# A change to a kernel

A Trainium2 kernel in raw Bass. Each change is traced through the code before it is run; then its result is given, and at the end why.

## The inputs

From the reference program:

~~~python
D_MODEL = 1024
BATCH = 1
SEQ = 256
DEPTH = 1
FOURIER_GROUPS = 4
FOURIER_GROUP_DIM = 128
D_FOURIER = FOURIER_GROUPS * FOURIER_GROUP_DIM
D_CONV = D_MODEL
CONV_WIDTH = 3
N_BRANCHES = 2
D_IN_PROJ = D_FOURIER + 3 * D_CONV + N_BRANCHES * D_MODEL
N_EXPERTS = 16
EC_CAPACITY = 2
D_EXPERT = 2048
N_MOD = 6
RMS_EPS = 1e-6
PLE_DIM = 256
HEAD_DIM = 64
DIFF_HEADS = 4
DIFF_QK = 2 * HEAD_DIM
DIFF_V = 2 * HEAD_DIM
DIFF_WIDTH = DIFF_HEADS * DIFF_V
DIL_HEADS = 8
DIL_WIDTH = DIL_HEADS * HEAD_DIM
DIL_PATTERNS = ((128, 1), (512, 4), (2048, 16))
MIX_WIDTH = DIFF_WIDTH + DIL_WIDTH
Q_BLOCK = 128
NORM_EPS = 1e-6
MASK_VALUE = -1e30
IN_SPLIT_SIZES = (
    DIFF_HEADS * DIFF_QK,
    DIFF_HEADS * DIFF_QK,
    DIFF_WIDTH,
    DIL_WIDTH,
    DIL_WIDTH,
    DIL_WIDTH,
    MIX_WIDTH,
)
IN_WIDTH = sum(IN_SPLIT_SIZES)
IN_SPLIT_IDX = tuple(int(v) for v in np.cumsum(IN_SPLIT_SIZES)[:-1])
_drawn_inputs = setup_inputs
def setup_inputs(seed=0):
    out = dict(first_inputs(seed))
    for name, value in second_inputs(seed + 1).items():
        if name != "x":
            out[name + "_2"] = value
    return out
def setup_inputs(seed=0):
    import zlib
    import numpy as np
    out = dict(_drawn_inputs(seed))
    spreads = {}
    factors = {'b_ada': 2.724,
     'g_norm_mix': 6.513,
     'b_gate': 8.0,
     'g_norm_moe': 8.0,
     'b_router': 8.0,
     'g_final': 2.761,
     'mix_norm_g_2': 4.783,
     'diff_q_norm_g_2': 8.0,
     'diff_k_norm_g_2': 8.0,
     'lambda_q1_2': 4.313,
     'lambda_k1_2': 3.138,
     'lambda_k2_2': 2.794,
     'diff_sub_norm_g_2': 8.0,
     'dil_q_norm_g_2': 8.0,
     'dil_k_norm_g_2': 8.0,
     'ple_norm_g_2': 8.0}
    for name, (base, spread) in spreads.items():
        noise = np.random.default_rng([zlib.crc32(name.encode()), seed]).standard_normal(out[name].shape)
        drawn = base * np.exp(spread * noise) if base else spread * noise
        out[name] = __import__('jax').numpy.asarray(drawn.astype(out[name].dtype))
    for name, factor in factors.items():
        out[name] = (out[name] * factor).astype(out[name].dtype)
    return out
~~~

## The kernel

This version passes the check below. Parts that the changes do not touch are left out, as marked.

~~~python
from contextlib import ExitStack
import numpy as np
import concourse.bass as bass
from concourse import mybir
F32 = mybir.dt.float32
F32R = mybir.dt.float32r
ALU = mybir.AluOpType
ACT = mybir.ActivationFunctionType
AX = mybir.AxisListType
P = 128
SEQ, D = 256, 1024
TT = SEQ // P
KD = D // P
BANK = 512
DF = 512
FG = DF // P
NE, CAP, DE = 16, 32, 2048
SLOT = 2048
# ... lines 19 to 24 left out
HALF = BANK // 2
FREQ = SEQ // 2 + 1
HEAD_SLOTS = ADA0 + WIN + ADA1 + ADA2 + WF + WCO + WO
EXPERT_SLOTS = 24
HEAD_PARTS, HEAD_RING = 4, RING - 4
# ... lines 30 to 33 left out
C_C, C_GMIX, C_BADA, C_GMOE, C_MIX2, C_PLE, C_BGATE, C_CONV = 0, 8, 16, 64, 72, 80, 88, 104
EARLY = 64
# ... lines 36 to 52 left out
    bias = np.stack(diff + dil, 1)
    return {n: np.ascontiguousarray(v, dtype=np.float32) for n, v in
            dict(dft_seq=dft_seq, dft_group=dft_group, small=small, bias=bias).items()}
HEAD_UNITS = [("fourier_in", 2), ("v0", 2), ("c0", 2), ("seq01", 0), ("seq23", 0), ("v1", 2),
              ("group", 0), ("b0", 2), ("c1", 2), ("b1", 2), ("ga0", 2), ("ga1", 2), ("ya0", 1), ("ya1", 1),
# ... lines 58 to 64 stand in the diff
              ("turn_cat0", 0), ("pv_dil1", 0), ("turn_cat1", 0)]
SCORES_AFTER = {"scale_row": 0, "k_dil": 1, "turn_w1": 2, "turn_e0b": 3}
ROWS_UNITS = ("fourier_in", "q_diff", "k_diff", "v_diff", "q_dil", "k_dil", "v_dil")
ADA_PER_UNIT = {6: 2, 7: 2, 8: 2, 9: 1, 10: 1, 11: 1, 12: 2, 13: 1, 14: 1, 15: 2, 16: 1}
ADA_ORDER = iter([(b, k) for b in (1, 2) for k in range(KD)])
ADA_BEFORE = {u: [next(ADA_ORDER) for _ in range(n)] for u, n in ADA_PER_UNIT.items()}
IN_CHUNK = {"fourier_in": 0, "v0": 1, "v1": 2, "b0": 3, "b1": 4, "c0": 5, "c1": 6, "ga0": 7, "ga1": 8, "gb0": 9, "gb1": 10}
IN2_CHUNK = {"q_diff": 0, "k_diff": 1, "v_diff": 2, "q_dil": 3, "k_dil": 4, "v_dil": 5, "z0": 6, "z1": 7}
WO_COLUMNS = (0, 2, 1, 3)
# ... lines 74 to 76 left out
def build(nc, t, out):
    ctx = ExitStack()
    with ctx:
        def sem(name):
            return ctx.enter_context(nc.semaphore(name))
# ... lines 82 to 84 left out
        psum = ctx.enter_context(nc.psum_tensor("psum", [P, 8, BANK], F32))
# ... lines 86 to 92 left out
        def shaped(ap, **dims):
            names = list(dims)
            return ap.rearrange(f"p ({' '.join(names)}) -> p {' '.join(names)}", **dims)
# ... lines 96 to 98 left out
        xr = shaped(xr_flat, t=TT, d=D)
# ... lines 100 to 103 left out
        ident, slot_no = small[:, 0:P], small[:, P:P + CAP]
        ones = own(P)
        col = own(P)
# ... lines 107 to 109 left out
        spare_root = own(1)
        c_act = own(KD)
        mod_t = own(48)
        mod_a = own(2 * KD)
        quad_shift, quad_scale = mod_t[:, 0:KD], mod_t[:, KD:2 * KD]
        quad_col = [col[:, at:at + KD] for at in (C_C, C_BADA + Q_GATE_M, C_BADA + Q_GATE_F)]
        stat = shaped(own(5 * 4 * TT), n=5, c=4, t=TT)
# ... lines 117 to 138 left out
        c_rep = shaped(area(0, 256), k=KD, r=32)
# ... lines 140 to 149 left out
        vec3 = area(2568, 2 * P)
        vec4 = area(2824, 4 * P)
        vec1, vec2, sig_c = area(3336, P), area(9736, P), area(3464, KD)
# ... lines 153 to 196 left out
        def pairwise(rows, k):
            return rows.rearrange("q (m p j) -> q m p j", p=P, j=2)[:, k // 2, :, k % 2]
        def quadwise(rows, j):
            return rows.rearrange("q (p j) -> q p j", j=4)[:, :, j]
        def bank(b, **dims):
            return shaped(psum[:, b, :], **dims) if dims else psum[:, b, :]
        x_loaded, tables_loaded, vec_loaded, lam_loaded = (sem(n) for n in ("x_loaded", "tables_loaded", "vec_loaded", "lam_loaded"))
# ... lines 204 to 206 left out
        step_kept, step_turned, step_ready = sem("step_rows_kept"), sem("step_rows_turned"), sem("step_ready")
        raw_kept, part_hi, part_lo = sem("turned_x_kept"), sem("part_hi_ready"), sem("part_lo_ready")
# ... lines 209 to 215 left out
        vec_turned, vec_ready = sem("vec_turned"), sem("vec_ready")
        sig_c_ready, c_ready = sem("sig_c_ready"), sem("c_ready")
# ... lines 218 to 221 left out
        squared, mean_ready, root_ready, scale_ready, xr_ready = (sem(n) for n in ("squared", "mean_ready", "root_ready", "scale_ready", "xr_ready"))
        norm_turned = sem("norm_turned")
# ... lines 224 to 253 left out
        def rows_of(w, cols, k0, nk):
            return w[k0 * P:(k0 + nk) * P, cols[0]:cols[1]].rearrange("(k p) n -> p k n", p=P)
        def columns(w, n, first=0):
            return [rows_of(w, ((first + i) * HALF, (first + i + 1) * HALF), 0, KD) for i in range(n)]
        def row_halves(w, chunk):
            return [rows_of(w, (chunk * BANK, (chunk + 1) * BANK), FG * i, FG) for i in range(2)]
        w_ada, w_in, w_in2 = t["w_ada"][0], t["w_in"][0], t["w_in_2"][0]
        ada = [[rows_of(w_ada, (b * SLOT, (b + 1) * SLOT), k, 1) for k in range(KD)] for b in range(3)]
        head_stream, first_slot, unit_slots = [], {}, {}
# ... lines 263 to 282 stand in the diff
        mod_slots_all = [s for slots in mod_slots.values() for s in slots]
        opening_w = [s for name in OPENING for s in unit_slots[name]]
        for u, (name, _) in enumerate(HEAD_UNITS):
            if name in OPENING:
                continue
            for b, k in ADA_BEFORE.get(u, ()):
                first_slot[f"ada{b}_{k}"] = len(head_stream)
                head_stream.append(ada[b][k])
            first_slot[name] = len(head_stream)
# ... lines 292 to 324 left out
        def place(s):
            if s < HEAD_SLOTS:
                return head_position(s)
            if s < FIRST_TAIL:
                return expert_place(s - HEAD_SLOTS)
            return TAIL_START + (s - FIRST_TAIL) % TAIL_RING
# ... lines 331 to 340 left out
        loaded = {p: sem(f"place{p}_loaded") for p in sorted({p for p, _ in landing.values()})}
        def slot_in(s, **dims):
            return shaped(ring[:, place(s), :], **dims)
        def released(e):
            return max(b for b in range(e) if expert_place(b) == expert_place(e)) + 1
        def arrived(eng, s):
            p, n = landing[s]
            eng.wait_ge(loaded[p], 16 * n)
# ... lines 349 to 353 left out
        part_before = {s: head_split[n - HEAD_PARTS] for n, s in enumerate(head_split) if n >= HEAD_PARTS}
# ... lines 355 to 418 left out
        v = shaped(room(5), t=TT, d=D)
        szt = shaped(room(6), k=KD, s=SEQ)
        block = ctx.enter_context(nc.Block())
        @block.sync
        def _(sp):
            def load_slot(s):
# ... lines 425 to 435 stand in the diff
                    sp.wait_ge(slot_used, s - HEAD_RING + 1)
                sp.dma_start(slot_in(s, k=FG, n=BANK)[:, rows, :], head_stream[s][:, rows, :]).then_inc(opening_loaded[name], 16)
            sp.dma_start(x, t["x"][0].rearrange("(t p) d -> p t d", p=P)).then_inc(x_loaded, 16)
            for st in range(STEPS):
                for slot in mod_slots[st]:
# ... lines 441 to 443 left out
            for s in range(OPENING_SLOTS, HEAD_SLOTS):
                if s == unit_slots["v1"][-1] + 1:
                    sp.dma_start(dfts, t["dft_seq"].rearrange("(t p) n -> p t n", p=P)).then_inc(dft_loaded, 16)
                    sp.dma_start(dftg, t["dft_group"]).then_inc(dft_loaded, 16)
                if s >= HEAD_RING:
                    sp.wait_ge(slot_used, s - HEAD_RING + 1)
                    sum_moved_on(sp, s - HEAD_RING)
                load_slot(s)
            def load_expert(i, e, slots):
# ... lines 453 to 457 left out
                src = w[:, first:first + 4 * k * P, :].rearrange("e (p k) n -> p (e k) n", k=4 * k)[:, e % 4 * k:(e % 4 + slots) * k, :]
# ... lines 459 to 463 left out
                sp.dma_start(shaped(to, k=slots * k, n=src.shape[2]), src).then_inc(loaded[at], 16)
            def load_first(d):
                load_expert(0, 2 * d, 2)
            for d in range(4):
                sp.wait_ge(slot_used, HEAD_SLOTS - HEAD_RING + 2 * d + 2)
# ... lines 469 to 471 left out
            sp.wait_ge(z_ready, 4)
            sp.wait_ge(gate_row_done, 4)
            for d in (PAIRS, PAIRS + 1):
                load_first(d)
            for used, d in ((2, 4), (2, 6), (4, 5), (4, 7)):
                sp.wait_ge(slot_used, HEAD_SLOTS - WO + used)
                load_first(d)
            sp.wait_ge(slot_used, HEAD_SLOTS)
            for e in (EXPERT_SLOTS - 4, EXPERT_SLOTS - 3):
                load_expert(0, e, 1)
            for e in (EXPERT_SLOTS - 2, EXPERT_SLOTS - 1):
                sp.wait_ge(slot_used, HEAD_SLOTS + released(e))
# ... lines 484 to 490 left out
            for e, n in loads_between(EXPERT_SLOTS, 2 * EXPERT_SLOTS):
                sp.wait_ge(slot_used, HEAD_SLOTS + released(e + n - 1))
                load_expert(0, e, n)
            with sp.Fori(1, NE // 2 - 1) as i:
                for e, n in loads_between(2 * EXPERT_SLOTS, 4 * EXPERT_SLOTS):
                    sp.wait_ge(slot_used, 2 * EXPERT_SLOTS * i + (HEAD_SLOTS - 2 * EXPERT_SLOTS + released(e + n - 1)))
                    load_expert(i, e, n)
            for e, n in loads_between((NE - 2) * EXPERT_SLOTS, NE * EXPERT_SLOTS - 4):
                sp.wait_ge(slot_used, HEAD_SLOTS + released(e + n - 1))
                load_expert(NE // 2 - 1, e, n)
            for e in range(NE * EXPERT_SLOTS - 4, NE * EXPERT_SLOTS):
                sp.wait_ge(slot_used, HEAD_SLOTS + released(e))
                load_expert(NE // 2 - 1, e, 1)
            for n, src in enumerate(tail_stream):
                s = FIRST_TAIL + n
                sp.wait_ge(slot_used, FIRST_TAIL - TAIL_RING + n + 1 if n < TAIL_RING else s - TAIL_RING + 1)
                if s == first_slot["q_diff"]:
                    for half, name in enumerate(OPENING[0:2]):
                        rows = slice(2 * half, 2 * half + 2)
                        sp.dma_start(slot_in(s, k=FG, n=BANK)[:, rows, :], src[:, rows, :]).then_inc(opening_loaded[name], 16)
                else:
                    sp.dma_start(slot_in(s, k=src.shape[1], n=src.shape[2]), src).then_inc(loaded[place(s)], 16)
            for c in range(3):
                sp.wait_ge(out_ready, TT * (c + 1))
                cols = slice(c * HALF, (c + 1) * HALF)
# ... lines 516 to 521 left out
        def _(pool):
            nc.gpsimd.memset(ones, 1.0).then_inc(memset_done, 1)
            nc.gpsimd.memset(cv[:, :, 0:1], 0.0).then_inc(memset_done, 1)
            nc.gpsimd.memset(cv[:, :, 257:258], 0.0).then_inc(memset_done, 1)
            for at, src in late_vectors(t):
                pool.dma_start(vec1[at:at + src.shape[0], :], src).then_inc(vec_loaded, 16)
            b_ada = t["b_ada"][0]
            for n, src in enumerate((t["g_norm_moe"][0], b_ada[Q_SHIFT_F * P:Q_SHIFT_F * P + D], b_ada[Q_SCALE_F * P:Q_SCALE_F * P + D])):
                pool.dma_start(vec3[4 * n:4 * n + 4, :], src.rearrange("(m c) -> m c", m=4)).then_inc(vec_loaded, 16)
                pool.dma_start(vec4[2 * n:2 * n + 2, :], src.rearrange("(m c) -> m c", m=2)).then_inc(vec_loaded, 16)
            for row, name in enumerate(("diff_q_norm_g_2", "diff_k_norm_g_2", "dil_q_norm_g_2", "dil_k_norm_g_2")):
                for half in range(2):
                    pool.dma_start(vec2[row:row + 1, half * DH:(half + 1) * DH], t[name]).then_inc(gain_loaded, 16)
# ... lines 535 to 544 left out
            for row, q in ((gm_row, Q_GATE_M), (gf_row, Q_GATE_F)):
                pool.dma_start(row, t["b_ada"][0, q * P:q * P + D].partition_broadcast(P)).then_inc(gate_bias_loaded, 16)
# ... lines 547 to 549 left out
            pool.dma_start(w_pp, rows_of(t["w_ple_proj_2"][0], (0, D), 0, 2)).then_inc(pp_loaded, 16)
# ... lines 551 to 554 left out
        def _(pe):
            mm = nc.tensor.matmul
# ... lines 557 to 567 left out
            def split_slot(s, **dims):
                if s == first_slot["q_diff"]:
                    pe.wait_ge(first_lo, STEPS * len(OPENING) + 1)
# ... lines 571 to 581 left out
            def half_product(s, u, i, act_parts):
                w = split_slot(s, k=FG, n=BANK)
                for j in range(2):
                    for c in range(2):
                        at = slice((2 * j + c) * P, (2 * j + c + 1) * P)
                        for kk in range(FG):
                            k = FG * i + kk
                            last = split_product(bank(head_pair(u) + j, c=2, s=SEQ)[:, c, :], [h[:, kk, at] for h in w],
                                                 [a[:, k, :] for a in act_parts], k == 0 and c == 0, k == KD - 1 and c == 1)
                    if j == 0 and i:
                        end_first(last)
                return last
            def half_products(s, u, act_parts, others=0):
# ... lines 595 to 637 stand in the diff
                for tt in range(TT):
                    for k in range(KD):
                        if await_k and tt == 0:
                            await_k(k)
# ... lines 642 to 646 left out
            def rows_product(s, u, await_pair=None):
                for i in range(2):
                    w = split_slot(s + i, k=FG, n=BANK)
                    for pair in range(2) if await_pair else (None,):
                        if await_pair:
                            await_pair(2 * i + pair)
                        for tt in range(TT):
                            for kk in (2 * pair, 2 * pair + 1) if await_pair else range(FG):
# ... lines 655 to 666 left out
            def turn_quarter(rows, q, b):
                for c in range(2):
                    for tt in range(TT):
                        to = bank(b, c=2, t=TT, m=P)[:, c, tt, :]
                        cols = slice((2 * q + c) * P, (2 * q + c + 1) * P)
                        last = nc.tensor.transpose(to, rows[:, tt, cols], ident)
                last.then_inc(norm_turned, 1)
            def sum_partitions(b, to):
                pe.wait_ge(ada_added, ada_adds_before[b, KD - 1])
                for g in range(4):
# ... lines 677 to 692 stand in the diff
                nc.tensor.transpose(psum[:, 6, (2 + st % 2) * P:(3 + st % 2) * P], step_rows, ident).then_inc(step_turned, 1)
            def turn_modulation(b, to):
                pe.wait_ge(mod_rows_ready, b)
                for c in range(4):
                    last = nc.tensor.transpose(bank(to, c=4, m=P)[:, c, :], pairwise(mod_rows[b], c), ident)
                last.then_inc(mod_turned, 1)
            def turn_quads(b, to):
                for j in range(4):
                    last = nc.tensor.transpose(bank(to, c=4, m=P)[:, j, :], quadwise(mod_rows[b], j), ident)
                last.then_inc(quad_turned, 1)
            def keep_busy(n):
                for _ in range(n):
                    mm(psum[:, 2, 0:P], ones, ones, start=True, stop=True)
            pe.wait_ge(memset_done, 1)
            keep_busy(12)
            pe.wait_ge(tables_loaded, 16)
            pe.wait_ge(c_loaded, 16)
# ... lines 710 to 740 stand in the diff
                if st + 1 < STEPS:
                    modulation(st + 1)
                    opening_columns(st, "c0", lambda: turn_step(st + 1))
                else:
                    opening_columns(st, "c0")
            for u, (name, slots) in enumerate(HEAD_UNITS):
# ... lines 747 to 754 left out
                elif name in ("seq01", "seq23"):
                    if name == "seq01":
                        pe.wait_ge(dft_loaded, 32)
                        await_read(pe, free, head_u["fourier_in"])
# ... lines 759 to 763 left out
                elif name == "group":
                    await_read(pe, free, head_u["seq23"])
                    for j in range(2):
                        for c in range(2):
                            to, g = bank(2 * (u % 2) + j, c=2, s=SEQ)[:, c, :], 2 * j + c
                            for mirrored, cols in ((False, slice(0, FREQ)), (True, slice(FREQ, SEQ))):
                                for part in range(2):
                                    half = ab[:, g, part * FREQ:(part + 1) * FREQ]
# ... lines 772 to 796 left out
            def gate_row(g, b, first):
                for n in range(2):
                    r = 32 * (first + n)
                    mm(bank(4 + 2 * g + n), ones[r:r + 1, :], mod_rows[b][r:r + 1, :], start=True, stop=True,
                       tile_position=(r, 0)).then_inc(gate_row_done, 1)
# ... lines 802 to 878 left out
            def gather(h):
                for tt in range(TT):
                    for g in range(4):
                        cols = x[:, tt, g // 2 * BANK:(g // 2 + 1) * BANK].rearrange("q (p j) -> q p j", j=4)[:, :, g % 2 * 2:g % 2 * 2 + 2]
# ... lines 883 to 999 left out
            def out_product(i):
                pe.wait_ge(yt_ready, i + 1)
                w = split_slot(first_slot["w_out"] + i, k=2, n=D)
                for n in range(2):
                    for kk in range(2):
                        k = 2 * i + kk
                        for tt in range(TT):
                            last = split_product(bank(4 + 2 * tt + n), [a[:, k, tt * P:(tt + 1) * P] for a in (ht_hi, ht_lo)],
                                                 [h[:, kk, n * BANK:(n + 1) * BANK] for h in w], k == 0, k == KD - 1)
                    if i == 3 and n == 0:
                        last.then_inc(out_half, 1)
                last.then_inc(slot_used, 1)
# ... lines 1012 to 1018 stand in the diff
                elif name in ("z0", "z1"):
                    transposed_product(first_slot[name], u, (ht_hi, ht_lo))
                elif name in IN2_CHUNK:
                    rows_product(first_slot[name], u, await_entry if u == 0 else None)
# ... lines 1023 to 1040 left out
                elif name.startswith("turn_e"):
                    a, part = int(name[6]), "ab".index(name[7])
# ... lines 1043 to 1100 left out
        def _(act):
            f = nc.scalar.activation
            count = [0]
            def link(ins):
                count[0] += 1
                ins.then_inc(act_chain, 1)
                act.wait_ge(act_chain, count[0])
            def load_vector(at, src, loaded_by):
                act.dma_start(vec1[at:at + src.shape[0], :], src).then_inc(loaded_by, 16)
# ... lines 1110 to 1114 left out
            def squares(n, wait, rows=x, unused=xr):
                for tt in range(TT):
                    wait(tt)
                    f(unused[:, tt, :], rows[:, tt, :], ACT.Square, accum_out=stat[:, n, 0, tt:tt + 1]).then_inc(squared, 1)
            def load_root():
                f(spare_root, ones[:, 0:1], ACT.Sqrt)
            def load_exp():
                f(spare_root, ones[:, 0:1], ACT.Exp)
            def half_squares(n, tt):
                cols = slice(n * BANK, (n + 1) * BANK)
                f(xr[:, tt, cols], x[:, tt, cols], ACT.Square, accum_out=half_sum[:, n, tt:tt + 1]).then_inc(squared, 1)
            def roots(n):
                act.wait_ge(mean_ready, n + 1)
                f(stat[:, n, 2, :], stat[:, n, 1, :], ACT.Sqrt).then_inc(root_ready, 1)
            def split_ahead(slots):
                for s in slots:
                    arrived(act, s)
                    if s in part_before:
                        act.wait_ge(slot_used, part_before[s] + 1)
                    f(ring_r[part_place[s]][:], ring[:, place(s), :], ACT.Copy).then_inc(hi_ready, 1)
# ... lines 1135 to 1141 left out
            def split_entry(half):
                s = first_slot["q_diff"]
                cols = slice(half * SLOT // 2, (half + 1) * SLOT // 2)
                act.wait_ge(opening_loaded[OPENING[half]], 16 * (STEPS + 1))
# ... lines 1146 to 1157 stand in the diff
            def weigh_ada(b, k):
                s = first_slot[f"ada{b}_{k}"]
                arrived(act, s)
                w = ring[:, place(s), :]
                f(w, w, ACT.Copy, scale=c_act[:, k:k + 1]).then_inc(ada_weighted, 1)
            def modulation_rows(b, from_bank):
# ... lines 1164 to 1173 stand in the diff
                act.wait_ge(slot_used, mod_slots[st][-1] + 1)
                if st:
                    act.wait_ge(step_turned, st)
# ... lines 1177 to 1202 stand in the diff
                for part, k in ADA_BEFORE.get(u + 1, ()):
                    if k == 0:
                        weigh_ada(part, k)
                if name in ("yb0", "yb1"):
                    modulation_rows(1 + int(name[2]), 4 + int(name[2]))
                if name == "fourier_in":
                    await_bank(act, "head", u, 0)
                    f(u_rows[:, 0, :], bank(b), ACT.Copy).then_inc(free[b], 1)
                elif name in ("v0", "v1"):
# ... lines 1212 to 1247 left out
            def quarter_squares(i):
                for tt in range(TT):
                    cols = slice(WO_COLUMNS[i] * HALF, (WO_COLUMNS[i] + 1) * HALF)
# ... lines 1251 to 1253 left out
                    f(squares_out[tt], x[:, tt, cols], ACT.Square, accum_out=quarter_sum[:, i, tt:tt + 1]).then_inc(squared, 1)
# ... lines 1255 to 1271 left out
            def expert(i, h):
                act.wait_ge(slot_used, 2 * EXPERT_SLOTS * i + (HEAD_SLOTS + h * EXPERT_SLOTS + 8))
                f(sig_a, bank(0), ACT.Sigmoid).then_inc(sig_ready, 1)
# ... lines 1275 to 1435 left out
            for c in range(4):
                for tt in range(TT):
# ... lines 1438 to 1441 left out
                    f(gt[:, tt, c * HALF:(c + 1) * HALF], bank(gate_bank(c, tt))[:, 0:HALF], ACT.Sigmoid,
                      scale=stat[:, 4, 3, tt:tt + 1]).then_inc(gate_sig, 1)
        @block.vector
        def _(dve):
            count = [0]
            V = nc.vector
            def link(ins):
                count[0] += 1
                ins.then_inc(dve_chain, 1)
                dve.wait_ge(dve_chain, count[0])
            sums_before = [0, 2, 2 + X_MIXED, 6 + X_MIXED, 8 + X_MIXED]
            def mean_rows(n, halves=False, quarters=False):
                dve.wait_ge(squared, sums_before[n] + (4 if halves else X_MIXED if quarters else 2))
                if halves:
                    link(V.tensor_tensor(stat[:, n, 0, :], half_sum[:, 0, :], half_sum[:, 1, :], ALU.add))
                if quarters:
                    link(V.tensor_reduce(stat[:, n, 0, :], quarter_sum.rearrange("p i t -> p t i"), AX.X, ALU.add))
                V.tensor_scalar(stat[:, n, 1, :], stat[:, n, 0, :], 1.0 / D, EPS, ALU.mult, ALU.add).then_inc(mean_ready, 1)
            def root_rows(n):
                dve.wait_ge(root_ready, n + 1)
                V.reciprocal(stat[:, n, 3, :], stat[:, n, 2, :]).then_inc(scale_ready, 1)
                dve.wait_ge(scale_ready, n + 1)
            def norm_rows(n, halves=False):
                mean_rows(n, halves)
                root_rows(n)
            def norm_diagonal(n):
                for tt in range(TT):
                    V.tensor_scalar(diag_r[:, tt, :], ident, stat[:, n, 3, tt:tt + 1], None, ALU.mult).then_inc(xr_ready, 1)
# ... lines 1470 to 1476 left out
            def split_pair(q, b, scale, at):
                dve.wait_ge(norm_hi, at + q + 1)
                for k in (2 * q, 2 * q + 1):
                    ins = V.scalar_tensor_tensor(ht_lo[:, k, :], bank(b, c=2, s=SEQ)[:, k % 2, :], scale[:, k:k + 1],
# ... lines 1481 to 1484 left out
            def split_entry(half):
                s = first_slot["q_diff"]
                cols = slice(half * SLOT // 2, (half + 1) * SLOT // 2)
                if half:
                    dve.wait_ge(hi_ready, split_no[s] + 1)
                else:
                    dve.wait_ge(first_hi, STEPS * len(OPENING) + 1)
                V.tensor_tensor(ring_r[place(s)][:, cols], ring[:, place(s), cols], ring_r[part_place[s]][:, cols].bitcast(F32),
                                ALU.subtract).then_inc(lo_ready if half else first_lo, 1)
            def modulation_columns(b, from_bank):
                dve.wait_ge(mod_turned, b)
# ... lines 1496 to 1510 stand in the diff
                dve.wait_ge(vec_ready, 2)
                for n, at in enumerate((C_GMOE, C_BADA + Q_SHIFT_F, C_BADA + Q_SCALE_F)):
                    src = psum[:, 7, 2 * P:2 * P + 32].rearrange("p (j r) -> p r j", j=2)[:, 4 * n:4 * n + 4, :]
                    V.tensor_copy(col[:, at:at + KD].rearrange("p (m j) -> p m j", j=2), src)
                    src = psum[:, 7, 2 * P + 32:2 * P + 64].rearrange("p (j r) -> p r j", j=4)[:, 2 * n:2 * n + 2, :]
                    ins = V.tensor_copy(quad_col[n].rearrange("p (m j) -> p m j", j=4), src)
                ins.then_inc(vec_ready, 1)
                dve.wait_ge(vec_ready, 3)
            def add_ada(b, k):
                s = first_slot[f"ada{b}_{k}"]
                arrived(dve, s)
                w, before = (ring[:, place(first_slot[f"ada{b}_{n}"]), :] for n in (k, k - 1))
                if k == 1:
                    dve.wait_ge(ada_weighted, b)
                else:
# ... lines 1526 to 1568 stand in the diff
                    V.tensor_tensor(mix_gain, gain[:, 5:5 + KD], col[:, C_MIX2:C_MIX2 + KD], ALU.mult)
                    V.tensor_scalar(sub_gain, gain[:, 4:5], 1.0 - LAM_INIT, None, ALU.mult).then_inc(mod_ready, 1)
            def convolve(n):
                await_read(dve, free, head_u[f"c{n}"])
                for tap in range(3):
                    for c in range(4):
                        w = C_CONV + tap * KD + 4 * n + c
                        src = cv[:, c, tap:tap + SEQ]
                        if tap == 0:
                            ins = V.tensor_scalar(conv[:, c, :], src, col[:, w:w + 1], None, ALU.mult)
                        else:
                            ins = V.scalar_tensor_tensor(conv[:, c, :], src, col[:, w:w + 1], conv[:, c, :], ALU.mult, ALU.add)
                    link(ins)
            for u, (name, _) in enumerate(HEAD_UNITS):
# ... lines 1583 to 1626 left out
                elif name in ("yb0", "yb1"):
                    await_read(dve, free, head_u["gb" + name[2]])
                    await_read(dve, free, head_u["ya" + name[2]])
                    for j in range(2):
# ... lines 1631 to 1634 left out
                        V.tensor_tensor(ga[:, k:k + 2, :], ga[:, k:k + 2, :], gate, ALU.add).then_inc(free[b + j], 1)
# ... lines 1636 to 1658 left out
            for g, row in ((0, gm_row), (1, gf_row)):
                for n in range(2):
                    dve.wait_ge(gate_row_done, 2 * g + n + 1)
                    cols = slice(n * BANK, (n + 1) * BANK)
# ... lines 1663 to 1672 left out
            def mix_quarter(i, tt):
                c = WO_COLUMNS[i]
                cols = slice(c * HALF, (c + 1) * HALF)
# ... lines 1676 to 1704 left out
            for tt in range(TT):
                ins = V.scalar_tensor_tensor(logit[:, tt, :], psum[:, 5, tt * NE:(tt + 1) * NE], stat[:, 1, 3, tt:tt + 1], base, ALU.mult, ALU.add)
# ... lines 1707 to 1726 left out
            def gathered_rows(h, n):
# ... lines 1728 to 1731 left out
                turned = bank(2)[:, HALF:].rearrange("p (j m s) -> p m j s", j=2, s=CAP)
# ... lines 1733 to 1773 left out
            def head_rows(n, name, width, heads, target):
# ... lines 1775 to 1778 left out
                for tt in range(TT):
                    rows = target(tt).rearrange("p (h e) -> p h e", h=heads)
# ... lines 1781 to 1800 left out
            def diff_weights(a):
# ... lines 1802 to 1808 left out
                for hh in range(4):
                    ins = V.scalar_tensor_tensor(s[:, 2 * hh, :], s[:, 2 * hh + 1, :], soft[:, a, 3, 2 * hh + 1:2 * hh + 2], s[:, 2 * hh, :],
# ... lines 1811 to 1823 left out
            def cat_gate(i):
                u = tail_u[f"turn_cat{i}"]
                dve.wait_ge(z_gated, 2 * i + 2)
                for j in range(2):
                    await_bank(dve, "tail", u, j)
                    b, k = 2 * (u % 2) + j, 4 * i + 2 * j
                    if i == 0:
                        ins = V.scalar_tensor_tensor(szt[:, k:k + 2, :], bank(b, c=2, s=SEQ), sub_gain, szt[:, k:k + 2, :], ALU.mult, ALU.mult)
                    else:
                        ins = V.tensor_tensor(szt[:, k:k + 2, :], bank(b, c=2, s=SEQ), szt[:, k:k + 2, :], ALU.mult)
# ... lines 1834 to 1875 left out
            def add_half(n):
                cols = slice(n * BANK, (n + 1) * BANK)
# ... lines 1878 to 1889 left out
            for n in range(2):
                cols = slice(n * BANK, (n + 1) * BANK)
# ... lines 1892 to 1981 left out
            for c in range(4):
                cols = slice(c * HALF, (c + 1) * HALF)
# ... lines 1984 to 1995 left out
LATE_VECTORS = 11
# ... lines 1997 to 2013 left out
~~~

## The check

Each version is built for the chip and then run in the instruction-level simulator with its race detector on. The run must end, and the outputs must be finite and agree with the reference within bounds. A version can fail by a data race, a semaphore race, a deadlock, NaN or inf, wrong values, a read of memory that it has not written, or a refusal by the build. The simulator fills memory that was never written with NaN and refuses most reads of bytes that still belong to an earlier tile. The race detector takes semaphore waits and drains, with what follows from them, as order. Queue order serves between TensorE's matmuls and transposes, except in the row-tile case below; on another engine it does not order a compute instruction's write after an earlier compute instruction's read, whatever the distance. It also counts as data races, when nothing orders them, two engines on one PSUM bank and 32-partition quadrant, reads included; two matmuls from different row tiles of one tiling mode into one bank and quadrant; and two Pool instructions in which different Q7 cores both read or both write the same 16 partitions, the cores being counted from each operand's start partition. A wait on an engine's compute instruction covers its earlier compute instructions. Most reads of SBUF or PSUM bytes last written under another tensor's name are refused, padding included.

## Change 1, to the kernel above

~~~diff
--- before.py
+++ after.py
@@ -58,7 +58,8 @@
               ("gb0", 2), ("gb1", 2), ("yb0", 2), ("yb1", 2)]
 MIX_UNIT = len(HEAD_UNITS)
 OPENING = ("fourier_in", "v0", "c0")
-STEPS, STEP_K = 4, 2
+STEP_KS = ((0, 1), (1, 1), (2, 2), (4, 2), (6, 2))
+STEPS = len(STEP_KS)
 TAIL_UNITS = [("q_diff", 2), ("k_diff", 2), ("q_dil", 2), ("turn_k_diff", 0), ("turn_q_diff", 0), ("scale_row", 0), ("k_dil", 2),
               ("v_diff", 2), ("v_dil", 2), ("turn_w0", 0), ("turn_k_dil", 0), ("turn_q_dil", 0), ("turn_w1", 0), ("pv_diff", 0),
               ("z0", 2), ("turn_e0a", 0), ("turn_e0b", 0), ("pv_dil0", 0), ("z1", 2), ("turn_e1a", 0), ("turn_e1b", 0),
@@ -263,20 +264,21 @@
         mod_slots = {}
         by_part = w_ada.rearrange("(k p) (s d) -> p k s d", p=P, d=D)
         def add_modulation(st):
-            mod_slots[st] = [len(head_stream), len(head_stream) + 1]
-            cols = slice(st * STEP_K * P, (st + 1) * STEP_K * P)
-            for half in range(2):
-                head_stream.append(by_part[:, FG * half:FG * half + FG, 0:2, cols])
+            k0, n = STEP_KS[st]
+            mod_slots[st] = [len(head_stream) + half for half in range(n)]
+            for half in range(n):
+                rows = slice(half * KD // n, (half + 1) * KD // n)
+                head_stream.append(by_part[:, rows, 0:2, k0 * P:(k0 + n) * P])
         def add_opening(name, i):
             unit_slots.setdefault(name, []).append(len(head_stream))
             head_stream.append(row_halves(w_in, IN_CHUNK[name])[i])
-        add_modulation(0)
-        add_modulation(1)
+        for st in range(3):
+            add_modulation(st)
         add_opening("fourier_in", 0)
         add_opening("v0", 0)
-        add_modulation(2)
+        add_modulation(3)
         add_opening("c0", 0)
-        add_modulation(3)
+        add_modulation(4)
         for name in OPENING:
             add_opening(name, 1)
         OPENING_SLOTS = len(head_stream)
@@ -425,11 +427,13 @@
                 src = head_stream[s]
                 sp.dma_start(slot_in(s, k=src.shape[1], n=src.shape[2]), src).then_inc(loaded[place(s)], 16)
             def load_modulation(s):
+                src = head_stream[s]
                 for part in range(2):
-                    sp.dma_start(slot_in(s, k=FG, part=2, n=STEP_K * P)[:, :, part, :], head_stream[s][:, :, part, :]).then_inc(loaded[place(s)], 16)
+                    sp.dma_start(slot_in(s, k=src.shape[1], part=2, n=src.shape[3])[:, :, part, :], src[:, :, part, :]).then_inc(loaded[place(s)], 16)
             def load_opening(name, st):
-                s = unit_slots[name][st // 2]
-                rows = slice(STEP_K * (st % 2), STEP_K * (st % 2) + STEP_K)
+                k0, n = STEP_KS[st]
+                s = unit_slots[name][k0 // FG]
+                rows = slice(k0 % FG, k0 % FG + n)
                 if st:
                     sp.wait_ge(opening_loaded[name], 16 * st)
                 if s >= HEAD_RING:
@@ -595,43 +599,45 @@
                 for i in range(2):
                     half_product(s + i, u, i, act_parts).then_inc(slot_used, 1 if i else 1 + others)
             def opening_slot(st, name):
-                s = unit_slots[name][st // 2]
+                s = unit_slots[name][STEP_KS[st][0] // FG]
                 return [shaped(ring_r[p][:], k=FG, n=BANK) for p in (part_place[s], place(s))]
             def opening_rows(st):
                 b = head_pair(0)
+                k0, n = STEP_KS[st]
                 w_hi, w_lo = opening_slot(st, "fourier_in")
-                for k in range(STEP_K * st, STEP_K * st + STEP_K):
+                for k in range(k0, k0 + n):
                     acts = [[a[:, k, tt * P:(tt + 1) * P] for tt in range(TT)] for a in (ht_hi, ht_lo)]
                     pe.wait_ge(part_hi, k + 1)
-                    if k == STEP_K * st:
+                    if k == k0:
                         pe.wait_ge(first_hi, len(OPENING) * st + 1)
                     for tt in range(TT):
                         mm(bank(b + tt), acts[0][tt], w_hi[:, k % FG, :], start=(k == 0), stop=False)
                     pe.wait_ge(part_lo, k + 1)
                     for tt in range(TT):
                         mm(bank(b + tt), acts[1][tt], w_hi[:, k % FG, :], start=False, stop=False)
-                    if k == STEP_K * st:
+                    if k == k0:
                         pe.wait_ge(first_lo, len(OPENING) * st + 1)
                     for tt in range(TT):
                         last = mm(bank(b + tt), acts[0][tt], w_lo[:, k % FG, :], start=False, stop=(k == KD - 1))
                         if k == KD - 1 and tt == 0:
                             end_first(last)
-                if st % 2:
+                if (k0 + n) % FG == 0:
                     last.then_inc(slot_used, 1)
             def opening_columns(st, name, between=None):
                 pe.wait_ge(first_lo, len(OPENING) * st + OPENING.index(name) + 1)
+                k0, n = STEP_KS[st]
                 w = opening_slot(st, name)
                 for j in range(2):
                     for c in range(2):
                         at = slice((2 * j + c) * P, (2 * j + c + 1) * P)
-                        for k in range(STEP_K * st, STEP_K * st + STEP_K):
+                        for k in range(k0, k0 + n):
                             last = split_product(bank(head_pair(head_u[name]) + j, c=2, s=SEQ)[:, c, :], [h[:, k % FG, at] for h in w],
                                                  (ht_hi[:, k, :], ht_lo[:, k, :]), k == 0 and c == 0, k == KD - 1 and c == 1)
                         if j == 0 and c == 0 and between:
                             between()
                     if j == 0 and st == STEPS - 1:
                         end_first(last)
-                if st % 2:
+                if (k0 + n) % FG == 0:
                     last.then_inc(slot_used, 1)
             def columns_rows(s, to, act_parts, await_k=None, before_last=None):
                 w = split_slot(s, k=KD, n=HALF)
@@ -677,16 +683,22 @@
                     last = mm(psum[32 * g:32 * g + 32, to, :], ones[:, 0:32], slot_in(first_slot[f"ada{b}_{KD - 1}"], g=4, n=512)[:, g, :],
                               start=True, stop=True, tile_position=(0, 32 * g))
                 last.then_inc(ada_summed, 1)
-            def modulation(st, halves=range(2)):
-                for half in halves:
-                    s = mod_slots[st][half]
+            def modulation(st):
+                k0, n = STEP_KS[st]
+                for half, s in enumerate(mod_slots[st]):
                     arrived(pe, s)
-                    w = slot_in(s, k=FG, n=BANK)
                     for kk in range(FG):
-                        k = FG * half + kk
                         for g in range(4):
-                            last = mm(psum[32 * g:32 * g + 32, 6, st % 2 * P:(st % 2 + 1) * P], c_rep[:, k, :], w[:, kk, g * P:(g + 1) * P],
-                                      start=(k == 0), stop=(k == KD - 1), tile_position=(0, 32 * g))
+                            if n == 1:
+                                k = kk + FG * (g // 2)
+                                w = slot_in(s, k=KD, part=2, n=P)[:, k, g % 2, :]
+                                start, stop = kk == 0, kk == FG - 1
+                            else:
+                                k = FG * half + kk
+                                w = slot_in(s, k=FG, n=BANK)[:, kk, g * P:(g + 1) * P]
+                                start, stop = k == 0, k == KD - 1
+                            last = mm(psum[32 * g:32 * g + 32, 6, st % 2 * P:(st % 2 + 1) * P], c_rep[:, k, :], w,
+                                      start=start, stop=stop, tile_position=(0, 32 * g))
                     last.then_inc(slot_used, 1)
             def turn_step(st):
                 pe.wait_ge(step_kept, st + 1)
@@ -710,31 +722,33 @@
             nc.tensor.transpose(psum[:, 7, 0:KD], vec1[C_C:C_C + KD, :], ident[0:KD, 0:KD]).then_inc(c_turned, 1)
             pe.wait_ge(early_vec_loaded, 16 * 2)
             nc.tensor.transpose(psum[:, 3, 0:EARLY], vec1[0:EARLY, :], ident[0:EARLY, 0:EARLY]).then_inc(vec_turned, 1)
-            keep_busy(6)
+            keep_busy(4)
+            pe.wait_ge(c_ready, 1)
+            modulation(0)
             pe.wait_ge(xr_ready, 2)
             turn_quarter(xr, 0, 0)
-            pe.wait_ge(c_ready, 1)
-            modulation(0, (0,))
+            turn_step(0)
+            pe.wait_ge(xr_ready, 4)
             turn_quarter(xr, 1, 1)
             turn_quarter(xr, 2, 4)
-            modulation(0, (1,))
-            turn_quarter(xr, 3, 5)
-            turn_step(0)
-            pe.wait_ge(vec_loaded, 16 * LATE_VECTORS)
-            nc.tensor.transpose(psum[:, 7, P:P + P - EARLY], vec1[EARLY:P, :], ident[EARLY:P, EARLY:P])
-            for j in range(2):
-                last = nc.tensor.transpose(psum[:, 7, 2 * P + 16 * j:2 * P + 16 * j + 12], pairwise(vec3[0:12, :], j), ident[0:12, 0:12])
-            for j in range(4):
-                last = nc.tensor.transpose(psum[:, 7, 2 * P + 32 + 8 * j:2 * P + 32 + 8 * j + 6], quadwise(vec4[0:6, :], j), ident[0:6, 0:6])
-            last.then_inc(vec_turned, 1)
+            def turn_late_vectors():
+                pe.wait_ge(vec_loaded, 16 * LATE_VECTORS)
+                nc.tensor.transpose(psum[:, 7, P:P + P - EARLY], vec1[EARLY:P, :], ident[EARLY:P, EARLY:P])
+                for j in range(2):
+                    last = nc.tensor.transpose(psum[:, 7, 2 * P + 16 * j:2 * P + 16 * j + 12], pairwise(vec3[0:12, :], j), ident[0:12, 0:12])
+                for j in range(4):
+                    last = nc.tensor.transpose(psum[:, 7, 2 * P + 32 + 8 * j:2 * P + 32 + 8 * j + 6], quadwise(vec4[0:6, :], j), ident[0:6, 0:6])
+                last.then_inc(vec_turned, 1)
             for st in range(STEPS):
                 opening_rows(st)
                 if st == 0:
+                    turn_quarter(xr, 3, 5)
                     pe.wait_ge(raw_kept, 2)
                 opening_columns(st, "v0")
                 if st == 0:
+                    turn_late_vectors()
                     pe.wait_ge(raw_kept, 4)
-                if st == 1:
+                if st == 2:
                     pe.wait_ge(gain_loaded, 160)
                     pe.wait_ge(vec_ready, 3)
                     nc.tensor.transpose(psum[:, 7, 3 * P:3 * P + 5 + KD], vec2[0:5 + KD, :], ident[0:5 + KD, 0:5 + KD]).then_inc(gain_turned, 1)
@@ -1012,7 +1026,7 @@
             for u, (name, slots) in enumerate(TAIL_UNITS):
                 begin(tfree, u)
                 if name == "scale_row":
-                    pe.wait_ge(xr_ready, 4)
+                    pe.wait_ge(xr_ready, 6)
                     for tt in range(TT):
                         last = mm(psum[:, 2 * (u % 2) + tt, 0:P], ones, diag_r[:, tt, :], start=True, stop=True)
                         end_first(last) if tt == 0 else end_second(last, 0)
@@ -1146,12 +1160,14 @@
                 if half == 0:
                     act.wait_ge(slot_used, part_before[s] + 1)
                 f(ring_r[part_place[s]][:, cols], ring[:, place(s), cols], ACT.Copy).then_inc(hi_ready if half else first_hi, 1)
+            def load_sigmoid():
+                f(spare_root, ones[:, 0:1], ACT.Sigmoid)
             act.wait_ge(memset_done, 1)
-            load_root()
+            load_sigmoid()
             squares(0, lambda tt: act.wait_ge(x_loaded, 16))
-            roots(0)
             act.wait_ge(c_turned, 1)
             f(sig_c, psum[:, 7, 0:KD], ACT.Sigmoid).then_inc(sig_c_ready, 1)
+            roots(0)
             def keep_raw(q, b):
                 act.wait_ge(norm_turned, q + 1)
                 f(norm_raw[:, 2 * q:2 * q + 2, :], bank(b, c=2, s=SEQ), ACT.Copy).then_inc(raw_kept, 1)
@@ -1164,10 +1180,11 @@
                 act.wait_ge(ada_summed, b)
                 f(mod_rows[b], bank(from_bank), ACT.Copy).then_inc(mod_rows_ready, 1)
             def split_opening(st, name):
-                s = unit_slots[name][st // 2]
-                cols = slice(st % 2 * SLOT // 2, (st % 2 + 1) * SLOT // 2)
+                k0, n = STEP_KS[st]
+                s = unit_slots[name][k0 // FG]
+                cols = slice(k0 % FG * BANK, (k0 % FG + n) * BANK)
                 act.wait_ge(opening_loaded[name], 16 * (st + 1))
-                if s in part_before and st % 2 == 0:
+                if s in part_before and k0 % FG == 0:
                     act.wait_ge(slot_used, part_before[s] + 1)
                 f(ring_r[part_place[s]][:, cols], ring[:, place(s), cols], ACT.Copy).then_inc(first_hi, 1)
             def keep_step(st):
@@ -1177,26 +1194,29 @@
                 f(step_rows, psum[:, 6, st % 2 * P:(st % 2 + 1) * P], ACT.Copy).then_inc(step_kept, 1)
             def step_hi(st):
                 act.wait_ge(step_ready, st + 1)
-                for k in range(STEP_K * st, STEP_K * st + STEP_K):
+                k0, n = STEP_KS[st]
+                for k in range(k0, k0 + n):
                     f(ht_hi[:, k, :], norm_raw[:, k, :], ACT.Identity, scale=mod_a[:, k:k + 1], bias=mod_t[:, k:k + 1]).then_inc(part_hi, 1)
+            split_opening(0, "fourier_in")
+            keep_step(0)
             keep_raw(0, 0)
+            step_hi(0)
+            split_opening(0, "v0")
             keep_raw(1, 1)
             keep_raw(2, 4)
-            keep_step(0)
-            split_opening(0, "fourier_in")
-            step_hi(0)
-            split_opening(0, "v0")
             keep_raw(3, 5)
             split_opening(0, "c0")
             for st in range(1, STEPS):
                 split_opening(st, "fourier_in")
-                if st == 1:
+                if st < 3:
                     keep_step(st)
                 split_opening(st, "v0")
-                if st > 1:
+                if st >= 3:
                     keep_step(st)
                 step_hi(st)
                 split_opening(st, "c0")
+                if st == 2:
+                    load_sigmoid()
             for u, (name, _) in enumerate(HEAD_UNITS):
                 b = head_pair(u)
                 split_ahead(head_ahead[u])
@@ -1496,15 +1516,17 @@
                 src = bank(from_bank, c=4, g=4, r=32)[:, :, :, 0].rearrange("p c g -> p g c")
                 at = slice(16 * b, 16 * b + 16)
                 link(V.tensor_tensor(shaped(mod_t[:, at], g=4, c=4), src, shaped(col[:, C_BADA + 16 * b:C_BADA + 16 * b + 16], g=4, c=4), ALU.add))
-            norm_rows(0)
-            for tt in range(TT):
-                V.tensor_scalar(xr[:, tt, :], x[:, tt, :], stat[:, 0, 3, tt:tt + 1], None, ALU.mult).then_inc(xr_ready, 1)
+            mean_rows(0)
             dve.wait_ge(sig_c_ready, 1)
             link(V.tensor_tensor(c_act, psum[:, 7, 0:KD], sig_c, ALU.mult))
             V.tensor_copy(c_rep, c_act.unsqueeze(2).broadcast_to([P, KD, 32])).then_inc(c_ready, 1)
             dve.wait_ge(vec_turned, 1)
             V.tensor_copy(col[:, 0:EARLY], psum[:, 3, 0:EARLY]).then_inc(vec_ready, 1)
             dve.wait_ge(vec_ready, 1)
+            root_rows(0)
+            for cols in (slice(0, 2 * P), slice(2 * P, D)):
+                for tt in range(TT):
+                    V.tensor_scalar(xr[:, tt, cols], x[:, tt, cols], stat[:, 0, 3, tt:tt + 1], None, ALU.mult).then_inc(xr_ready, 1)
             def late_columns():
                 dve.wait_ge(vec_turned, 2)
                 V.tensor_copy(col[:, EARLY:P], psum[:, 7, P:P + P - EARLY]).then_inc(vec_ready, 1)
@@ -1526,43 +1548,50 @@
                     dve.wait_ge(ada_added, ada_adds_before[b, k - 1])
                 V.scalar_tensor_tensor(w, w, c_act[:, k:k + 1], before, ALU.mult, ALU.add).then_inc(ada_added, 1)
             def split_opening(st, name):
-                s = unit_slots[name][st // 2]
-                cols = slice(st % 2 * SLOT // 2, (st % 2 + 1) * SLOT // 2)
+                k0, n = STEP_KS[st]
+                s = unit_slots[name][k0 // FG]
+                cols = slice(k0 % FG * BANK, (k0 % FG + n) * BANK)
                 dve.wait_ge(first_hi, len(OPENING) * st + OPENING.index(name) + 1)
                 V.tensor_tensor(ring_r[place(s)][:, cols], ring[:, place(s), cols], ring_r[part_place[s]][:, cols].bitcast(F32),
                                 ALU.subtract).then_inc(first_lo, 1)
             def step_columns(st):
                 dve.wait_ge(step_turned, st + 1)
-                ks = slice(STEP_K * st, STEP_K * st + STEP_K)
+                k0, n = STEP_KS[st]
+                ks = slice(k0, k0 + n)
                 by_part = lambda at: shaped(at, part=2, k=KD)[:, :, ks]
-                turned = shaped(psum[:, 6, (2 + st % 2) * P:(3 + st % 2) * P], part=2, g=STEP_K, r=32)[:, :, :, 0]
-                link(V.tensor_tensor(by_part(mod_t[:, 0:2 * KD]), turned, by_part(col[:, C_BADA:C_BADA + 2 * KD]), ALU.add))
-                V.scalar_tensor_tensor(mod_a[:, ks], by_part(mod_t[:, 0:2 * KD])[:, 1, :], 1.0,
-                                       col[:, C_GMIX + STEP_K * st:C_GMIX + STEP_K * (st + 1)], ALU.add, ALU.mult).then_inc(step_ready, 1)
+                turned = psum[:, 6, (2 + st % 2) * P:(3 + st % 2) * P]
+                sums = by_part(mod_t[:, 0:2 * KD])
+                if n == 1:
+                    halves = shaped(turned, half=2, part=2, r=32)[:, :, :, 0:1]
+                    link(V.tensor_tensor(sums, halves[:, 0], by_part(col[:, C_BADA:C_BADA + 2 * KD]), ALU.add))
+                    link(V.tensor_tensor(sums, halves[:, 1], sums, ALU.add))
+                else:
+                    link(V.tensor_tensor(sums, shaped(turned, part=2, g=n, r=32)[:, :, :, 0], by_part(col[:, C_BADA:C_BADA + 2 * KD]), ALU.add))
+                V.scalar_tensor_tensor(mod_a[:, ks], sums[:, 1, :], 1.0, col[:, C_GMIX + k0:C_GMIX + k0 + n], ALU.add, ALU.mult).then_inc(step_ready, 1)
                 dve.wait_ge(step_ready, st + 1)
             def step_lo(st, k):
-                dve.wait_ge(raw_kept, st + 1)
+                dve.wait_ge(raw_kept, k // 2 + 1)
                 link(V.tensor_scalar(norm_tmp[:, k, :], norm_raw[:, k, :], mod_a[:, k:k + 1], mod_t[:, k:k + 1], ALU.mult, ALU.add))
                 dve.wait_ge(part_hi, k + 1)
                 rest(ht_lo[:, k, :], norm_tmp[:, k, :], ht_hi[:, k, :], part_lo)
             step_columns(0)
             step_lo(0, 0)
             split_opening(0, "fourier_in")
-            step_lo(0, 1)
             split_opening(0, "v0")
             split_opening(0, "c0")
-            late_columns()
             for st in range(1, STEPS):
                 split_opening(st, "fourier_in")
-                if st > 1:
+                if st >= 3:
                     split_opening(st, "v0")
                 step_columns(st)
-                for k in range(STEP_K * st, STEP_K * st + STEP_K):
+                for k in range(STEP_KS[st][0], sum(STEP_KS[st])):
                     step_lo(st, k)
-                if st == 1:
+                if st < 3:
                     split_opening(st, "v0")
                 split_opening(st, "c0")
-                if st == 2:
+                if st == 1:
+                    late_columns()
+                if st == 3:
                     dve.wait_ge(gain_turned, 1)
                     V.tensor_copy(gain[:, 0:5 + KD], psum[:, 7, 3 * P:3 * P + 5 + KD]).then_inc(gain_ready, 1)
                     dve.wait_ge(gain_ready, 1)
~~~

### Trace

1. The hunks in order.
 - `STEP_KS` replaces the four equal steps with five, of 1, 1, 2, 2 and 2 chunks; `STEPS` becomes 5.
 - `add_modulation` uses one slot when n is 1 and two when n is 2; the stream order is rearranged.
 - `load_modulation`, `load_opening`: new shapes and rows.
 - `opening_slot`, `opening_rows`, `opening_columns`: k ranges and the `slot_used` conditions.
 - `modulation`: quadrant layout of bank 6 for n = 1.
 - PE prologue: `modulation(0)` and `turn_step(0)` move earlier; quarter 3 and the late vectors (bank 7) move later.
 - `scale_row`: `xr_ready` 4 to 6.
 - ACT: the sigmoid is loaded first, `roots(0)` comes after `sig_c`, the splits use new columns, and `keep_step(0)`, `keep_raw`, `step_hi(0)` are reordered.
 - DVE: the normalization is split by columns; `step_columns`, `step_lo` and `late_columns` change.

2. Slots. Modulation takes 1+1+2+2+2 = 8 slots, as before (4×2). The order is now mod0 = 0, mod1 = 1, mod2 = 2,3, fourier 4, v0 5, mod3 = 6,7, c0 8, mod4 = 9,10, second halves 11 to 13. `OPENING_SLOTS` remains 14. PE increments run: mod0 (1), mod1 in step 0 (2), mod2 in step 1 (4), then in step 2, where (2+2)%4 = 0, slots 4 and 5, mod3, slot 8; in step 3 mod4; in step 4 slots 11 to 13. That is stream order, so `mod_slots[st][-1] + 1` gives 1, 2, 4, 8, 11, each naming the right release.

3. Shapes. For n = 1 the rows are 0:8 and the slot holds 8×2×128 = 2048 elements; for n = 2 it holds 4×2×256 = 2048. Opening rows are 0, 1, 2:4, then 0:2 and 2:4 of the second slot; columns follow as 512 per k. The tail waits `STEPS * len(OPENING) + 1` become 16, which matches 5×3 earlier increments plus one. The hidden `landing` count still has two DMAs per modulation slot to describe; its lines are left out.

4. Does n = 1 modulation sum correctly? Quadrant g takes k = kk + 4*(g//2) and part g%2, with start at kk 0 and stop at kk 3. Its `start` clears bits by bank and quadrant, as the Trainium skill says of `first_mm`, so the four groups do not clear one another. After the transpose, columns 32g are (half, part). `halves[:, 0]` is [P, 2, 1], added to the bias, then `halves[:, 1]` is added; `link` follows each. Each instruction has one PSUM input, and the widths agree at [P, 2, 1].

5. Bank 6 reuse: can `modulation(1)` overwrite beside DVE's read? PE first passes `pe.wait_ge(part_hi, k + 1)` in `opening_rows(0)`. ACT produces that after `act.wait_ge(step_ready, st + 1)`, which follows DVE's reads. Later steps have the same chain, and ACT's read of bank 6 is closed by `step_kept`.

6. The xr columns. DVE writes columns 0:256 for two tt (`xr_ready` 2), then 256:1024 (`xr_ready` 4). Quarter 0 needs only 0:256; quarters 1 to 3 follow the wait for 4. `norm_diagonal` adds two more, hence 6 at `scale_row`. ACT's junk squares in xr are ordered before DVE by `squared`.

7. Bank 7. ACT's sigmoid read, DVE's `c_act` read and PE's late transposes are separated by `sig_c_ready` and `c_ready`. Late transposes come in PE step 0, DVE copies after its step 1, and PE waits `vec_ready` 3 in step 2 before the gain transpose. DVE step 1 needs nothing from PE step 2, so there is no cycle.

8. A wait cycle in the prologue? PE finishes `modulation(0)`, takes `xr_ready` 2, turns quarter 0, then waits `step_kept` 1. ACT reaches `keep_step(0)` after one DMA wait and `slot_used` 1. DVE reaches `step_columns(0)` on `step_turned` 1. PE in step 0 turns quarter 3 before asking for `raw_kept` 2 and 4, so ACT's `keep_raw(3, 5)` can proceed. `step_kept` 2 comes after `split_opening(1, "fourier_in")`, which needs only data loading. At step 3, ACT's v0 split waits `slot_used` 5, released by PE step 2. The chain runs forward.

9. Is ACT's own data ordered at the new prologue? The new order is:
 `keep_step(0)`, `keep_raw(0, 0)`, `step_hi(0)`.
 `keep_raw(0, 0)` writes `norm_raw[:, 0:2, :]` and does `.then_inc(raw_kept, 1)`. The next ACT instruction, in `step_hi(0)`, is `f(ht_hi[:, k, :], norm_raw[:, k, :], ...)` with k = 0. It reads the first half of that output. The only wait between is `step_ready` 1; ACT does not wait on `raw_kept`.

10. Does `step_ready` 1 imply that the write has finished? Its increment is on DVE's last instruction of `step_columns(0)`, behind `step_turned` 1. PE's `turn_step(0)` waits `step_kept` 1, which is ACT's `keep_step(0)`. In the old order `keep_raw(0, 0)` stood before `keep_step(0)`, so a wait reaching `keep_step` covered it. In the new order it stands after. PE's `norm_turned` 1 precedes the write. DVE's first `raw_kept` wait is in `step_lo(0, 0)`, after `step_columns(0)` has already raised `step_ready`. No semaphore path leads from the copy's completion to the read.

11. Could ACT's queue order close it? The Trainium skill states that in-order issue and the pipeline drain do not make a VectorE read-after-write safe without a semaphore, and also gives a stale ScalarE accumulator output used as the next op's `scale`. The code's own `link` on ACT exists for such cases. Here nothing stands between writer and reader, and `keep_raw` may well start after `step_ready` has already been raised, since it depends on a different PE instruction.

12. Other reads of `norm_raw`: `step_hi(1)` reads chunk 1 after `step_ready` 2, whose chain goes through `keep_step(1)`, after all `keep_raw` copies. Chunks 2 to 7 are covered likewise. DVE's `raw_kept, k // 2 + 1` is right for each k. The `spare_root` write at the second `load_sigmoid` is ordered behind the first through `squared` and `mean_ready`.

13. The arithmetic, slots and wait cycles hold on the printed lines. The one open place is `step_hi(0)` reading `norm_raw[:, 0, :]` straight after the ACT copy that writes it, with the old covering path through `keep_step(0)` lost in the reorder. It lies at the start of the kernel and does not depend on data. The forecast is a data race on `norm_raw`.

Verdict before the run: it fails with a data race (chance of passing: 12 in 100).

### Result

The version failed with a data race.

~~~text
RaceCondition: Single-core race (core 0)
READ(arena_66) without proper synchronization with prior op WRITE(arena_66) which is Activation instruction #12, but this READ is only synchronized with Activation instructions through #11.
Prior Instruction I-4483 : ACT Activation wait:S[norm_turned]>=1 out=[dt.float32@arena_66_set+15888:[[20400, 128], [1, 512]]] in=[dt.float32@psum_set:[[4096, 128], [1, 512]], 0, 1, 0] func=ActivationFunctionType.Copy  update:S[turned_x_kept]++1
Current Instruction I-4485 : ACT Activation wait:S[step_ready]>=1 out=[dt.float32r@ht_hi_67_set:[[2048, 128], [1, 256]]] in=[dt.float32@arena_66_set+15888:[[20400, 128], [1, 256]], dt.float32@arena_66_set+6608:[[20400, 128], [1, 1]], dt.float32@arena_66_set+6656:[[20400, 128], [1, 1]], 0] func=ActivationFunctionType.Identity  update:S[part_hi_ready]++1
~~~

## Trying a fix

Steps 9 to 11 found this fault. I-4483, Activation instruction #12, is `keep_raw(0, 0)`; I-4485 is `step_hi(0)`, covered only through #11. The read needs `raw_kept` 1. `step_hi(1)` reads chunk 1 of the same copy, so one ACT wait serves both.

~~~diff
--- before.py
+++ after.py
@@ -1201,4 +1201,5 @@
             keep_step(0)
             keep_raw(0, 0)
+            act.wait_ge(raw_kept, 1)
             step_hi(0)
             split_opening(0, "v0")
~~~

`raw_kept` 1 is the completion of the copy that writes chunks 0 and 1, and it is issued before the wait, so the read is ordered and no cycle arises. Later increments follow the wait on ACT. Steps 2 to 4 stay covered through `keep_step`. The remaining risk is a second fault in left-out lines, such as the `landing` counts or areas shared with the vectors now turned later. Chance of passing: 82 in 100.

The patched version passed the check.

The run confirms that the one wait closes the race and that no second fault lay behind it in the check; the patched version was not run on a chip. The patch cures the fault. It gives up only the freedom of `step_hi(0)` to read before the copy completes. Another place is the order: `keep_raw(0, 0)` put back before `keep_step(0)`, which gives up that part of the change. The forecast's remark on `landing` and shared areas was a guess at left-out lines.

## Why change 1 failed

The deciding rule is the check's: a semaphore wait or a drain, or what follows from them, must order an ACT read after an earlier ACT write of the same bytes. Before the change the copy stood ahead of `keep_step(0)`, so the chain through `step_kept` and `step_ready` covered it.

On a chip the harm is unclear. The Trainium skill reports stale same-engine reads for a ScalarE accumulator output used as the next op's `scale`, and for the tail of a VectorE result. Neither case is a ScalarE copy whose first half is read after a PE and DVE round trip. Not run.

The trace in hindsight. The forecast was right, by the right cause. Steps 9 and 10 decided it.

Step 11 is false in a side remark: `keep_raw` "may well start after `step_ready` has already been raised, since it depends on a different PE instruction". That instruction, `turn_quarter(xr, 0, 0)`, precedes `turn_step(0)` on PE, so `norm_turned` 1 comes first. The missing wait is unaffected.

Step 8's `slot_used` 5 rests on the left-out `head_split`, and step 3's landing count on left-out lines. The patched version, which adds only the `raw_kept` wait, settles the doubts of steps 2 to 8 as far as the check goes.

To carry over. When a reorder moves a compute producer past the instruction that starts a semaphore chain, recheck each later reader, on the same engine or another, that relied on that chain: its wait must cover the completion of the producer, or of a later compute instruction on the producer's engine, or, on the same engine, an explicit drain must stand between the two.
